# A change to a kernel

A Trainium2 kernel in raw Bass for eight cores. Each change is traced through the code before it is run; then its result is given, and at the end why.

## The inputs

From the reference program:

~~~python
D_MODEL = 1024
BATCH = 16
SEQ = 2048
DEPTH = 1
EPS = 1e-6
POOL_WINDOWS = (2, 4, 8, 16)
N_POOL_GROUPS = len(POOL_WINDOWS)
POOL_WIDTH = D_MODEL // 2
POOL_GC = POOL_WIDTH // N_POOL_GROUPS
HEAD_DIM = 64
N_Q_HEADS = (D_MODEL // 2) // HEAD_DIM
N_KV_HEADS = 2
GROUP = N_Q_HEADS // N_KV_HEADS
ATTN_WIDTH = N_Q_HEADS * HEAD_DIM
KV_WIDTH = N_KV_HEADS * HEAD_DIM
WINDOW = 128
BLOCK = 128
NEG_INF = -1e30
ROPE_THETA = 500000.0
ROT_DIM = HEAD_DIM // 4
N_BRANCHES = 2
GATE_WIDTH = N_BRANCHES * D_MODEL
IN_SPLITS = (POOL_WIDTH, POOL_WIDTH + ATTN_WIDTH, POOL_WIDTH + ATTN_WIDTH + KV_WIDTH,
             POOL_WIDTH + ATTN_WIDTH + 2 * KV_WIDTH)
IN_WIDTH = POOL_WIDTH + ATTN_WIDTH + 2 * KV_WIDTH + GATE_WIDTH
D_FF = 4 * D_MODEL
def setup_inputs(seed: int = 0) -> dict:
    key = jax.random.key(seed)
    ks = jax.random.split(key, 16)
    nrm = jax.random.normal
    f32 = jnp.float32
    def gain(k):
        return 1.0 + 0.1 * nrm(k, (DEPTH, D_MODEL), f32)
    return {
        "x": nrm(ks[0], (BATCH, SEQ, D_MODEL), f32),
        "g_mix_pre": gain(ks[1]),
        "w_in": nrm(ks[2], (DEPTH, D_MODEL, IN_WIDTH), f32) * D_MODEL ** -0.5,
        "b_in": 0.02 * nrm(ks[3], (DEPTH, IN_WIDTH), f32),
        "w_pool": nrm(ks[4], (DEPTH, N_POOL_GROUPS, POOL_GC, POOL_GC), f32) * POOL_GC ** -0.5,
        "pool_scale": 1.0 + 0.1 * nrm(ks[5], (DEPTH, POOL_WIDTH), f32),
        "attn_sinks": 0.5 * nrm(ks[6], (DEPTH, N_Q_HEADS), f32),
        "w_branch_pool": nrm(ks[7], (DEPTH, POOL_WIDTH, D_MODEL), f32) * POOL_WIDTH ** -0.5,
        "w_branch_attn": nrm(ks[8], (DEPTH, ATTN_WIDTH, D_MODEL), f32) * ATTN_WIDTH ** -0.5,
        "w_out": nrm(ks[9], (DEPTH, D_MODEL, D_MODEL), f32) * D_MODEL ** -0.5,
        "g_mix_post": gain(ks[10]),
        "g_mlp_pre": gain(ks[11]),
        "w_up": nrm(ks[12], (DEPTH, D_MODEL, D_FF), f32) * D_MODEL ** -0.5,
        "w_down": nrm(ks[13], (DEPTH, D_FF, D_MODEL), f32) * D_FF ** -0.5,
        "g_mlp_post": gain(ks[14]),
    }
~~~

## The kernel

This version passes the check below. Parts that the changes do not touch are left out, as marked.

~~~python
import contextlib
import numpy as np
import concourse.bass as bass
import concourse.mybir as mybir
from concourse.bass_utils import run_bass_kernel_spmd
F32 = mybir.dt.float32
BF16 = mybir.dt.bfloat16
I32 = mybir.dt.int32
AF = mybir.ActivationFunctionType
ALU = mybir.AluOpType
AX = mybir.AxisListType
NCORES = 8
D = 1024
SEQ = 2048
DFF = 4096
TOK_PER_CORE = 2 * SEQ
T = 512
NT = TOK_PER_CORE // T
LAST = NT - 1
EPS = 1e-6
ROPE_THETA = 500000.0
MAGIC = 12582912.0
FAR = 1e30
ENGINE_EVENTS = (
# ... lines 25 to 28 left out
class Events:
    def __init__(self, known):
        self.known = known
        self.seen = {}
        self.value = {}
        self.sem = {}
    def inc(self, sem, *key, by=1):
        self.value[sem] = self.value.get(sem, 0) + by
        self.seen[(sem,) + key] = (sem, self.value[sem])
        return self.sem[sem], by
    def same(self, sem, *key, as_):
        self.seen[(sem,) + key] = self.seen[as_]
    def ge(self, sem, *key):
        name, value = self.known[(sem,) + key] if self.known is not None else ("c_dve", 1)
        return self.sem[name], value
def build_once(known):
# ... lines 45 to 47 left out
    inc, same, ge = ev.inc, ev.same, ev.ge
    def din(name, shape):
        return nc.dram_tensor(name, shape, F32, kind="ExternalInput").ap()
# ... lines 51 to 66 left out
    y_d = nc.dram_tensor("y", [TOK_PER_CORE, D], F32, kind="ExternalOutput").ap()
    def scratch(name, shape, dt):
        return nc.dram_tensor(name, shape, dt, kind="Internal").ap()
# ... lines 70 to 76 left out
    def at(name, shape, dt, offset):
        n = 4 if dt in (F32, I32) else 2
        for d in shape[1:]:
            n *= d
        end[0] = max(end[0], offset + n)
        return nc.alloc_sbuf_tensor_at(name, shape, dt, offset=offset)
    place = [base]
    def sb(name, shape, dt):
        t = at(name, shape, dt, place[0])
        place[0] = (end[0] + 31) // 32 * 32
        return t
    zone_up = place[0]
    wqkv = sb("wqkv", [128, 8, 768], BF16)
    wu = sb("wu", [128, 8, 512], BF16)
    xin = sb("xin", [128, 2, 1024], F32)
# ... lines 92 to 100 left out
    ptp = sb("ptp", [128, 4, 128], BF16)
    vb = sb("vb", [128, 8, 128], BF16)
    place[0] = zone_up + 65536
    zone_mix = place[0]
    wmix = sb("wmix", [128, 8, 3072], BF16)
    wqkv_f = at("wqkv_f", [128, 8, 768], F32, zone_mix + 6144)
    wu_f = at("wu_f", [128, 8, 512], F32, zone_mix + 5 * 6144)
    zone_dn = zone_mix + 32768
# ... lines 109 to 123 left out
    zone_rl = place[0]
    bqkv = sb("bqkv", [128, 768], F32)
    cost = sb("cost", [128, 16, 8], F32)
    sint = sb("sint", [128, 16, 8], F32)
# ... lines 128 to 162 left out
    pa = es.enter_context(nc.psum_tensor("pa", [128, 1024], F32))
    pb = es.enter_context(nc.psum_tensor("pb", [128, 1024], F32))
    ps = es.enter_context(nc.psum_tensor("ps", [128, 2, 2, 256], F32))
    pt = es.enter_context(nc.psum_tensor("pt", [128, 512], F32))
    pv = es.enter_context(nc.psum_tensor("pv", [128, 512], F32))
    ps_bank = [ps[:, n, :, :].rearrange("p a b -> p (a b)") for n in range(2)]
    bank = [pa[:, 0:512], pa[:, 512:1024], pb[:, 0:512], pb[:, 512:1024], ps_bank[0], ps_bank[1], pt[:], pv[:]]
    def bank16(h):
        return bank[h].bitcast(BF16).rearrange("p (j n) -> p j n", j=8)
    pt16 = bank16(6)
    ps_alt = pa[:, :].rearrange("p (k g n) -> p k g n", k=2, g=2)
    tmpn = gt[:].rearrange("p a b n -> p a (b n)")
    diffs = (diff_even, diff_odd)
    wpoolf = gt[:, 0, 0, :].rearrange("p (g c) -> p g c", g=4)
    for name in ENGINE_EVENTS:
        ev.sem[name] = es.enter_context(nc.semaphore(name))
    dma_events = ["c_gpre", "c_qkv", "c_sink", "c_small", "c_gains", "w_qkv0", "w_qkv1", "w_u", "w_out", "gpost2"]
    dma_events += ["w_mix%d" % f for f in range(8)] + ["cast%d" % c for c in range(16)] + ["wl%d" % c for c in range(16)]
    dma_events += ["xl0", "xl1", "xl2", "xl3", "hst0", "hst1", "rl0", "rl1", "xs0", "xs1", "hs0", "hs1", "xb0", "xb1", "xb2", "ys0", "ys1", "ys2"]
    dma_events += ["ht%d" % n for n in range(12)] + ["h2t%d" % n for n in range(8)]
    for name in dma_events:
        ev.sem[name] = es.enter_context(nc.semaphore("d_" + name))
    PRE, POST, MLP, FF = range(4)
    def stat(kind, t, b, n):
        c = ((kind * 2 + t % 2) * 4 + b) * 4 + n
        return stats[:, c:c + 1]
    NM, SUM, REC = range(3)
    def small(hs, n):
        return att[:, hs % 2, n, :]
    def of_half(t8, h):
        return t8.rearrange("p (kv h g) -> p h kv g", kv=2, h=2)[:, h, :, :]
    def normed(a, hs):
        return ("pn_first" if a == 0 else "pn", a, hs)
    def block(a, hs):
        return (a % 4) * 4 + hs // 2
    def rows(n, b):
        r0 = n * T + b * 128
        return slice(r0, r0 + 128)
    def x_buffer(n, b):
        return xres[:, b % 2, :] if n < 2 and b >= 2 else xin[:, b % 2, :]
    def x_loaded(n, b):
        return "xl%d" % (b if n < 2 else b % 2)
    def score_bank(a, hs):
        return 0 if a == 0 and hs % 2 == 1 else 4
    def scores_of(a, hs):
        return ps_alt if score_bank(a, hs) == 0 else ps
    def score_part(a, hs, c0, c1):
        return scores_of(a, hs)[:, :, :, c0:c1].rearrange("p a b n -> p (a b) n")
    def key_columns(gb):
        return slice((15 - gb) * 128, (16 - gb) * 128)
    def h_bank(n, b):
        return (4, 5, 7, 6)[b] if n == 0 else 2
    def in_bank(n, c):
        return 2 + c % 2 if n == 0 else 4 + c % 2
    def wo_pair(t, b):
        return 0 if t < LAST - 1 or (b + LAST - t) % 2 == 0 else 2
    def sync_program(sp):
        def const(out, in_, sem, key=""):
            with nc.allow_non_contiguous_dma(reason="small constant load"):
                sp.dma_start(out=out, in_=in_).then_inc(*inc(sem, key, by=16))
        def load_x(n, b):
            if n == 1 or n == 2 and b < 2:
                sp.wait_ge(*ge("h", n - 1, b))
            elif n >= 2:
                sp.wait_ge(*ge("h", *divmod(n * 4 + b - 2, 4)))
            sp.dma_start(out=x_buffer(n, b), in_=x_d[rows(n, b), :]).then_inc(*inc(x_loaded(n, b), n, b, by=16))
        def norm_out(n, b):
            sp.wait_ge(*ge("h", n, b))
            sp.dma_start(out=h_d[rows(n, b), :], in_=htok[:, b % 2, :]).then_inc(*inc("hst%d" % (b % 2), n, b, by=16))
            if n * 4 + b + 2 < NT * 4:
                load_x(*divmod(n * 4 + b + 2, 4))
        def norm_back(n, b):
            sp.wait_ge(*ge("hst%d" % (b % 2), n, b))
            if n >= 3 and b == 0:
                sp.wait_ge(*ge("ga_mm", n - 3, 7))
            s = n % 3
            sp.dma_start_transpose(out=hT[:, s, :, b * 128:(b + 1) * 128], in_=h_d[rows(n, b), :]).then_inc(
                *inc("ht%d" % (s * 4 + b), n, b, by=16))
        def load_res(t, b):
            if t > 0 or b >= 2:
                before = divmod(t * 4 + b - 2, 4)
                sp.wait_ge(*ge("xs%d" % (b % 2), *before))
                sp.wait_ge(*ge("h2", *before))
            else:
                sp.wait_ge(*ge("h", 1, 2 + b))
            sp.dma_start(out=xres[:, b % 2, :], in_=x_d[rows(t, b), :]).then_inc(*inc("rl%d" % (b % 2), t, b, by=16))
        def store_x1(t, b):
            sp.wait_ge(*ge("x1", t, b))
            sp.dma_start(out=x1_d[rows(t, b), :], in_=xres[:, b % 2, :]).then_inc(*inc("xs%d" % (b % 2), t, b, by=16))
        def store_h2(t, b):
            sp.wait_ge(*ge("h2", t, b))
            sp.dma_start(out=h2_d[rows(t, b), :], in_=h2b[:, b % 2, :]).then_inc(*inc("hs%d" % (b % 2), t, b, by=16))
        def load_up(c):
            sp.wait_ge(*ge("cast%d" % c, 1))
            sp.dma_start(out=wup[:, 4 * c:4 * c + 4, :, :].rearrange("p j k n -> p j (k n)"),
                         in_=s_wup[4 * c:4 * c + 4].rearrange("j p n -> p j n")).then_inc(*inc("wl%d" % c, by=16))
        def load_dn(c):
            sp.wait_ge(*ge("cast%d" % (8 + c), 1))
            sp.dma_start(out=wdn[:, 4 * c:4 * c + 4, :],
                         in_=s_wdn[4 * c:4 * c + 4].rearrange("j p n -> p j n")).then_inc(*inc("wl%d" % (8 + c), by=16))
        def load_h2T(t):
            for b in range(4):
                sp.wait_ge(*ge("hs%d" % (b % 2), t, b))
                sp.dma_start_transpose(out=h2T[:, t % 2, :, b * 128:(b + 1) * 128], in_=h2_d[rows(t, b), :]).then_inc(
                    *inc("h2t%d" % ((t % 2) * 4 + b), t, by=16))
        load_x(0, 0)
        const(gpre[:], g_mix_pre.partition_broadcast(128), "c_gpre")
        for half in range(2):
            sp.dma_start(out=wqkv_f[:, half * 4:half * 4 + 4, :], in_=w_qkv[:, half * 4:half * 4 + 4, :]).then_inc(*inc("w_qkv%d" % half, by=16))
        load_x(0, 1)
        const(bqkv[:], b_qkv.partition_broadcast(128), "c_qkv")
        const(sink8[:], attn_sinks.partition_broadcast(128), "c_sink")
        load_x(0, 2)
        load_x(0, 3)
        sp.dma_start(out=wu_f[:], in_=w_u).then_inc(*inc("w_u", by=16))
        const(bug[:], b_ug, "c_small", "bug")
        const(pscale[:], pool_scale, "c_small", "pscale")
        const(wpoolf, w_pool, "c_small")
        for b in range(4):
            load_x(1, b)
        for b in range(2):
            load_x(2, b)
        for b in range(2):
            load_res(0, b)
        const(gpost[:], g_mix_post.partition_broadcast(128), "c_gains", "post")
        const(gpre2[:], g_mlp_pre.partition_broadcast(128), "c_gains")
        for t in range(-1, NT):
            if t == LAST:
                store_h2(t - 1, 1)
                load_res(t - 1, 3)
                store_x1(t - 1, 2)
            if t >= 1:
                store_x1(t - 1, 3)
                store_h2(t - 1, 2)
# ... lines 297 to 347 left out
        sp.dma_start(out=gpost2[:], in_=g_mlp_post.partition_broadcast(128)).then_inc(*inc("gpost2", by=16))
# ... lines 349 to 368 left out
            for b in range(4):
                n = t * 4 + b
                if t == LAST and b == 3:
                    for half in range(2):
                        cols = slice(half * 512, (half + 1) * 512)
                        sp.wait_ge(*ge("y_last", half))
                        sp.dma_start(out=y_d[rows(t, b), cols], in_=xb[:, n % 3, cols]).then_inc(*inc("ys%d" % (n % 3), n, by=16))
                    break
                sp.wait_ge(*ge("y", t, b))
                sp.dma_start(out=y_d[rows(t, b), :], in_=xb[:, n % 3, :]).then_inc(*inc("ys%d" % (n % 3), n, by=16))
                if n + 3 < NT * 4:
                    load_xb(*divmod(n + 3, 4))
        for n in range(NT * 4 - 3, NT * 4):
            sp.wait_ge(*ge("ys%d" % (n % 3), n))
    def tensor_program(pe):
        freed_by = {}
        def take(h, *released):
            if h in freed_by:
                pe.wait_ge(*ge(*freed_by[h]))
            freed_by[h] = released
        def qkv(n, b):
            take(2, "qkvp", n, b, 2)
            take(3, "qkvp", n, b, 2)
            pe.wait_ge(*(ge("hTc", n, b) if n < 2 else ge("ht%d" % (n % 3 * 4 + b), n, b)))
            for k in range(8):
                if n == 0 and b == 0 and k % 4 == 0:
                    pe.wait_ge(*ge("c_dve", "wqkv", k // 4))
                lhsT = hT[:, n % 3, k, b * 128:(b + 1) * 128]
                pe.matmul(pb[:, 0:512], lhsT=lhsT, rhs=wqkv[:, k, 0:512], start=k == 0, stop=k == 7)
                m = pe.matmul(pb[:, 512:768], lhsT=lhsT, rhs=wqkv[:, k, 512:768], start=k == 0, stop=k == 7)
            m.then_inc(*inc("qkv_mm", n, b))
        def h_transposes(n, b):
            h = h_bank(n, b)
            take(h, "hTc", n, b)
            pe.wait_ge(*ge("h", n, b))
            for k in range(8):
                m = pe.transpose(bank16(h)[:, k, :], htok[:, b % 2, k * 128:(k + 1) * 128], ident[:])
            m.then_inc(*inc("h_tr", n, b))
        def qk_transposes(n, b):
            take(6, "qkev", n, b, 1)
            pe.wait_ge(*ge("rope", n, b, 3))
            pe.wait_ge(*ge("qkvp", n, b, 2))
            for g in range(5):
                m = pe.transpose(pt16[:, g, :], qkb[:, b % 2, g * 128:(g + 1) * 128], ident[:])
            m.then_inc(*inc("qk_tr", n, b))
        def pool_in(n, c):
            take(in_bank(n, c), "u", n, c)
            if c == 0:
                for b in range(1, 4):
                    pe.wait_ge(*(ge("hTc", n, b) if n < 2 else ge("ht%d" % (n % 3 * 4 + b), n, b)))
                if n == 0:
                    pe.wait_ge(*ge("c_dve", "wu"))
            for k in range(8):
                m = pe.matmul(bank[in_bank(n, c)], lhsT=wu[:, k, c * 128:(c + 1) * 128], rhs=hT[:, n % 3, k, :], start=k == 0, stop=k == 7)
            m.then_inc(*inc("u_mm", n, c))
        def fuse(fo):
            take(0, "fused", fo)
            if fo == 0:
                pe.wait_ge(*ge("c_dve", "wpool"))
            for g in range(4):
                m = pe.matmul(bank[0][:, g * 128:(g + 1) * 128], lhsT=wpool[:, g, :],
                              rhs=wmix[:, fo, 2048 + g * 128:2048 + (g + 1) * 128], start=True, stop=True)
            m.then_inc(*inc("fuse_mm", fo))
        def scores(a, hs):
            tb, h = divmod(hs, 2)
            gb = block(a, hs)
            f = score_bank(a, hs)
            take(f, "ex", a, hs, 3)
            take(f + 1, "ex", a, hs, 3)
            s = scores_of(a, hs)
            pe.wait_ge(*ge("qkev", a, tb, 1))
            for g2 in range(2):
                for kv in range(2):
                    r0 = kv * 64
                    lhsT = qT[r0:r0 + 64, tb, 2 * h + g2, :]
                    if gb > 0:
                        m = pe.matmul(s[:, kv, g2, :], lhsT=lhsT, rhs=kT[r0:r0 + 64, (15 - gb) * 128:(17 - gb) * 128],
                                      start=True, stop=True, tile_position=(r0, 0))
                    else:
# ... lines 448 to 451 left out
        def prob_transposes(a, hs):
            take(6, "ptm", a, hs, 1)
            pe.wait_ge(*ge(*normed(a, hs)))
            for j in range(4):
                m = pe.transpose(pt16[:, j, :], pn[:, j, :], ident[:])
            m.then_inc(*inc("pt_mm", a, hs))
        def values(a, hs):
            h = hs % 2
            gb = block(a, hs)
            take(7, "yat", a, hs)
            pe.wait_ge(*ge("ptm", a, hs, 1))
            parts = ([(ptp, (gb - 1) % 8)] if gb > 0 else []) + [(ptc, gb % 8)]
            for n, (probs, ks) in enumerate(parts):
                for kv in range(2):
                    r0 = kv * 64
                    m = pe.matmul(pv[r0:r0 + 64, h * 256:(h + 1) * 256], lhsT=vb[:, ks, r0:r0 + 64],
                                  rhs=probs[:, 2 * kv:2 * kv + 2, :].rearrange("p j q -> p (j q)"),
                                  start=n == 0, stop=n == len(parts) - 1, tile_position=(0, r0))
                    if n == len(parts) - 1:
                        m.then_inc(*inc("pv_mm", a, hs) if kv == 1 else inc("pv_mm", a, hs, 0))
        def gate(t, fo, i):
            name = ("gp", "ga")[i]
            take(2 + i, name, t, fo)
            if t == 0 and i == (1 if fo < 2 else 0):
                pe.wait_ge(*ge("w_mix%d" % fo))
            for k in range(8):
                c0 = (k * 2 + i) * 128
                m = pe.matmul(bank[2 + i], lhsT=wmix[:, fo, c0:c0 + 128], rhs=hT[:, t % 3, k, :], start=k == 0, stop=k == 7)
            m.then_inc(*inc(name + "_mm", t, fo))
        def branch(t, fo, i):
            name = ("bp_mm", "ba_mm")[i]
            take(i, "t12", t, fo, i)
            if fo == 0 and i == 0:
                pe.wait_ge(*ge("diff", t, 3))
# ... lines 486 to 494 left out
        def mix_out(t, b):
            f = wo_pair(t, b)
            two = pa if f == 0 else pb
            take(f, "mixn", t, b)
            take(f + 1, "mixn", t, b)
            if t == 0 and b == 0:
                pe.wait_ge(*ge("w_out", 4))
            for k in range(8):
                if b == 0:
                    pe.wait_ge(*ge("merged", t, k))
                lhsT = merged[:, k, b * 128:(b + 1) * 128]
                pe.matmul(two[:, 0:512], lhsT=lhsT, rhs=wout[:, k, 0:512], start=k == 0, stop=k == 7)
                m = pe.matmul(two[:, 512:1024], lhsT=lhsT, rhs=wout[:, k, 512:1024], start=k == 0, stop=k == 7)
            m.then_inc(*inc("wo_mm", t, b))
        pe.wait_ge(*ge("c_dve", "ident"))
        h_transposes(0, 0)
        qkv(0, 0)
        h_transposes(0, 1)
        qkv(0, 1)
        qk_transposes(0, 0)
        scores(0, 0)
        h_transposes(0, 2)
        qk_transposes(0, 1)
        scores(0, 1)
        qkv(0, 2)
        h_transposes(0, 3)
        qkv(0, 3)
        qk_transposes(0, 2)
        prob_transposes(0, 0)
# ... lines 524 to 614 left out
    def scalar_program(sc):
        def pre_square(n, b):
            sc.wait_ge(*ge(x_loaded(n, b), n, b))
            if n > 0 or b >= 2:
                before = divmod(n * 4 + b - 2, 4)
                sc.wait_ge(*(ge("h_tr", *before) if before[0] < 2 else ge("hst%d" % (b % 2), *before)))
            sc.activation(out=htok[:, b % 2, :], in_=x_buffer(n, b), func=AF.Square, scale=1.0 / 32.0,
                          accum_out=stat(PRE, n, b, 0)).then_inc(*inc("presq", n, b))
        def copy_hT(n, b):
            sc.wait_ge(*ge("h_tr", n, b))
            sc.copy(out=hT[:, n, :, b * 128:(b + 1) * 128], in_=bank16(h_bank(n, b))).then_inc(*inc("hTc", n, b))
        def pool_in(n, c):
            sc.wait_ge(*ge("u_mm", n, c))
            if n > 0:
                sc.wait_ge(*ge("diff", n - 1, c))
                sc.wait_ge(*ge("halo", n - 1))
            sc.activation(out=up[:, c, 16:528], in_=bank[in_bank(n, c)], func=AF.Identity, bias=bug[:, c:c + 1]).then_inc(*inc("u", n, c))
        def qk_evict(n, b):
            gb = (n % 4) * 4 + b
            sc.wait_ge(*ge("qk_tr", n, b))
            if n > 0:
                sc.wait_ge(*ge("s_mm", n - 1, 2 * b + 1, 1))
            sc.activation(out=qT[:, b, :, :], in_=pt16[:, 0:4, :], func=AF.Copy, scale=-0.125).then_inc(*inc("qkev", n, b, 0))
            sc.copy(out=kT[:, key_columns(gb)], in_=pt16[:, 4, :]).then_inc(*inc("qkev", n, b, 1))
        def gate(t, fo, i):
            name = ("gp", "ga")[i]
            sc.wait_ge(*ge(name + "_mm", t, fo))
            if fo >= 2:
                sc.wait_ge(*ge("merged", t, fo - 2))
            elif t > 0:
                sc.wait_ge(*ge("x1", t - 1, 2 + fo))
            sc.activation(out=gt[:, fo % 2, i, :], in_=bank[2 + i], func=AF.Tanh, scale=0.5,
                          bias=bug[:, 4 + i * 8 + fo:5 + i * 8 + fo]).then_inc(*inc(name, t, fo))
        def exps(a, hs):
            sc.wait_ge(*ge("nm", a, hs))
            if a > 0 or hs > 0:
                sc.wait_ge(*ge(*normed(*divmod(a * 8 + hs - 1, 8))))
            for j in range(4):
                sc.activation(out=prob[:, j, 0:129], in_=score_part(a, hs, 0, 129)[:, j, :], func=AF.Exp, scale=-1.0,
                              bias=small(hs, NM)[:, j:j + 1], accum_out=small(hs, SUM)[:, j:j + 1]).then_inc(*inc("ex", a, hs, j))
        def prob_norm(a, hs):
            sc.wait_ge(*ge("rec", a, hs))
            sc.wait_ge(*ge("pt_mm", *divmod(a * 8 + hs - 1, 8)))
            for j in range(4):
                m = sc.activation(out=pn[:, j, :], in_=prob[:, j, 0:128], func=AF.Copy, scale=small(hs, REC)[:, j:j + 1])
            m.then_inc(*inc("pn", a, hs))
        def values(a, hs):
            tb, h = divmod(hs, 2)
            sc.wait_ge(*ge("pv_mm", a, hs))
            if a >= 2 and hs == 0:
                sc.wait_ge(*ge("ba_mm", a - 2, 7))
            sc.copy(out=yattn[:, a % 2, 2 * h:2 * h + 2, tb * 128:(tb + 1) * 128],
                    in_=pv[:, h * 256:(h + 1) * 256].rearrange("p (g q) -> p g q", g=2)).then_inc(*inc("yat", a, hs))
        def fuse(fo):
            sc.wait_ge(*ge("fuse_mm", fo))
            sc.copy(out=wmix[:, fo, 2048:2560], in_=bank[0]).then_inc(*inc("fused", fo))
        def post_square(t, b):
            sc.wait_ge(*ge("wo_mm", t, b))
            if b >= 2:
                sc.wait_ge(*ge("x1", t, b - 2))
            two = pa if wo_pair(t, b) == 0 else pb
            sc.activation(out=tmpn[:, b % 2, :], in_=two[:, :], func=AF.Square, scale=1.0 / 32.0,
                          accum_out=stat(POST, t, b, 0)).then_inc(*inc("postsq", t, b))
        def x1_square(t, b):
            sc.wait_ge(*ge("x1", t, b))
            if t > 0 or b >= 2:
                sc.wait_ge(*ge("hs%d" % (b % 2), *divmod(t * 4 + b - 2, 4)))
            sc.activation(out=h2b[:, b % 2, :], in_=xres[:, b % 2, :], func=AF.Square, scale=1.0 / 32.0,
                          accum_out=stat(MLP, t, b, 0)).then_inc(*inc("x1sq", t, b))
# ... lines 684 to 687 left out
        pre_square(0, 1)
        sc.wait_ge(*ge("c_dve", "ang"))
        sc.wait_ge(*ge("c_act", "first"))
        sc.activation(out=sint[:], in_=ang[:, 0, :, :], func=AF.Sin).then_inc(*inc("c_act", "sint"))
# ... lines 692 to 704 left out
        pre_square(1, 1)
        sc.wait_ge(*ge("c_dve", "consts"))
        for c in range(4):
            pool_in(0, c)
        qk_evict(0, 3)
        for t in range(-1, NT):
            a, n = t + 1, t + 2
            for fo in range(8):
# ... lines 713 to 731 left out
                if t == 0 and fo in SQUARES_2:
                    pre_square(2, SQUARES_2[fo])
                if t > 0 or t == 0 and fo >= 2:
                    gate(t, fo, 0)
                if t == 0:
                    fuse(fo)
                if 0 < a < NT and fo > 0:
                    exps(a, fo)
                if t > 0 or t == 0 and fo >= 2:
                    gate(t, fo, 1)
                if 0 < a < NT:
# ... lines 743 to 764 left out
        for t in range(NT):
# ... lines 766 to 776 left out
            for b in range(4):
# ... lines 778 to 784 left out
                sc.wait_ge(*ge("dn_mm", t, b))
                if t > 0 or b >= 2:
                    sc.wait_ge(*ge("y", *divmod(t * 4 + b - 2, 4)))
                else:
                    sc.wait_ge(*ge("x1", LAST, 2 + b))
                two = pa if b % 2 == 0 else pb
                sc.activation(out=tmp2[:, b % 2, :], in_=two[:, :], func=AF.Square, scale=1.0 / 32.0,
                              accum_out=stat(FF, t, b, 0)).then_inc(*inc("ffsq", t, b))
    def vector_program(ve):
        step = [0]
        def after(m):
            step[0] += 1
            m.then_inc(*inc("c_dve", step[0]))
            ve.wait_ge(*ge("c_dve", step[0]))
            return ("c_dve", step[0])
        def norm(n, b):
            ve.wait_ge(*ge("rs", PRE, n, b))
            if n == 0 and b == 0:
                ve.wait_ge(*ge("c_gpre", ""))
            ve.scalar_tensor_tensor(out=htok[:, b % 2, :], in0=x_buffer(n, b), scalar=stat(PRE, n, b, 2), in1=gpre[:],
                                    op0=ALU.mult, op1=ALU.mult).then_inc(*inc("h", n, b))
        def qkv(n, b):
            gb = (n % 4) * 4 + b
            ve.wait_ge(*ge("qkv_mm", n, b))
            if n == 0 and b == 0:
                ve.wait_ge(*ge("c_qkv", ""))
            if n >= 2:
                ve.wait_ge(*(ge("pv_mm", n - 2, 2 * b + 3) if b < 3 else ge("pv_mm", n - 1, 1)))
            ve.tensor_tensor(out=vb[:, gb % 8, :], in0=pb[:, 640:768], in1=bqkv[:, 640:768], op=ALU.add).then_inc(*inc("qkvp", n, b, 0))
            if n > 0 or b >= 2:
                before = divmod(n * 4 + b - 2, 4)
                ve.wait_ge(*ge("rope", *before, 3))
                ve.wait_ge(*ge("qk_tr", *before))
            heads = pb[:, 0:640].rearrange("p (h d) -> p h d", h=10)
            bias = bqkv[:, 0:640].rearrange("p (h d) -> p h d", h=10)
            ve.tensor_tensor(out=qkrot[:, b % 2, :, :], in0=heads[:, :, 0:16], in1=bias[:, :, 0:16],
                             op=ALU.add).then_inc(*inc("qkvp", n, b, 1))
            ve.tensor_tensor(out=qkb[:, b % 2, :].rearrange("p (h d) -> p h d", h=10)[:, :, 16:64], in0=heads[:, :, 16:64],
                             in1=bias[:, :, 16:64], op=ALU.add).then_inc(*inc("qkvp", n, b, 2))
        def score_max(a, hs):
            ve.wait_ge(*ge("s_mm", a, hs, 0))
            ve.wait_ge(*ge("s_mm", a, hs, 1))
            ve.tensor_scalar(out=scores_of(a, hs)[:, :, :, 128:129].rearrange("p a b n -> p a (b n)"), in0=of_half(sink8[:], hs % 2),
                             scalar1=-1.0, scalar2=None, op0=ALU.mult).then_inc(*inc("sk", a, hs))
            mask = maskp_i[:, 1:128].unsqueeze(1).broadcast_to([128, 4, 127])
            data = score_part(a, hs, 129, 256) if block(a, hs) > 0 else far[:].unsqueeze(1).broadcast_to([128, 4, 127])
            ve.copy_predicated(out=score_part(a, hs, 1, 128), mask=mask, data=data).then_inc(*inc("cp", a, hs))
            ve.wait_ge(*ge("cp", a, hs))
            ve.wait_ge(*ge("sk", a, hs))
            ve.tensor_reduce(out=small(hs, NM), in_=score_part(a, hs, 0, 129), axis=AX.X, op=ALU.min).then_inc(*inc("nm", a, hs))
        def prob_parts(a, hs):
            ve.wait_ge(*ge("pt_mm", a, hs))
            if a > 0 or hs > 0:
                ve.wait_ge(*ge("pv_mm", *divmod(a * 8 + hs - 1, 8)))
            ve.tensor_tensor(out=ptp[:], in0=pt16[:, 0:4, :], in1=maskp[:].unsqueeze(1).broadcast_to([128, 4, 128]),
                             op=ALU.mult).then_inc(*inc("ptm", a, hs, 0))
            ve.tensor_tensor(out=ptc[:], in0=pt16[:, 0:4, :], in1=maskc[:].unsqueeze(1).broadcast_to([128, 4, 128]),
                             op=ALU.mult).then_inc(*inc("ptm", a, hs, 1))
        def denominators(a, hs):
            ve.wait_ge(*ge("ex", a, hs, 3))
            ve.reciprocal(out=small(hs, REC), in_=small(hs, SUM)).then_inc(*inc("rec", a, hs))
        def merge(t, fo):
            for i, (gate, mm) in enumerate((("gp", "bp_mm"), ("ga", "ba_mm"))):
                ve.wait_ge(*ge(gate, t, fo))
                ve.wait_ge(*ge(mm, t, fo))
                g = gt[:, fo % 2, i, :]
                ve.scalar_tensor_tensor(out=g, in0=g, scalar=1.0, in1=bank[i], op0=ALU.add, op1=ALU.mult).then_inc(*inc("t12", t, fo, i))
        def post_gain(t, b):
            two = pa if wo_pair(t, b) == 0 else pb
            ve.wait_ge(*ge("postsq", t, b))
            if t == 0 and b == 0:
                ve.wait_ge(*ge("c_gains", ""))
            ve.tensor_tensor(out=tmpn[:, b % 2, :], in0=two[:, :], in1=gpost[:], op=ALU.mult).then_inc(*inc("mixn", t, b))
        def residual(t, b):
            ve.wait_ge(*ge("rs", POST, t, b))
            ve.wait_ge(*ge("mixn", t, b))
            ve.wait_ge(*ge("rl%d" % (b % 2), t, b))
            ve.scalar_tensor_tensor(out=xres[:, b % 2, :], in0=tmpn[:, b % 2, :], scalar=stat(POST, t, b, 2), in1=xres[:, b % 2, :],
                                    op0=ALU.mult, op1=ALU.add).then_inc(*inc("x1", t, b))
        def mlp_norm(t, b):
            ve.wait_ge(*ge("rs", MLP, t, b))
            ve.scalar_tensor_tensor(out=h2b[:, b % 2, :], in0=xres[:, b % 2, :], scalar=stat(MLP, t, b, 2), in1=gpre2[:],
                                    op0=ALU.mult, op1=ALU.mult).then_inc(*inc("h2", t, b))
        def last_block():
# ... lines 869 to 876 left out
            for half in range(2):
                cols = slice(half * 512, (half + 1) * 512)
                ve.wait_ge(*ge("ffn", LAST, 3, half))
                ve.scalar_tensor_tensor(out=xb[:, n % 3, cols], in0=tmp2[:, 1, cols], scalar=stat(FF, LAST, 3, 2), in1=xb[:, n % 3, cols],
                                        op0=ALU.mult, op1=ALU.add).then_inc(*inc("y_last", half))
        def pool_diff(a, gi):
            w = 2 ** (gi + 1)
# ... lines 884 to 889 left out
                                        op0=ALU.mult, op1=ALU.subtract)
            if a % 4 != 0:
                m.then_inc(*inc("diff", a, gi))
                return
            m.then_inc(*inc("win_d", a, gi, 0))
            ve.tensor_tensor(out=tmpc[:, 0:15], in0=cur[:, 16:31], in1=invc[:, gi, 0:15], op=ALU.mult).then_inc(*inc("win_d", a, gi, 1))
            ve.wait_ge(*ge("win_d", a, gi, 1))
            ve.tensor_tensor(out=diffT[:, gi, 0:15], in0=tmpc[:, 0:15], in1=up[:, gi, 16:31], op=ALU.subtract).then_inc(*inc("diff", a, gi))
            ve.wait_ge(*ge("diff", a, gi))
        after(ve.memset(far[:], FAR))
        ve.wait_ge(*ge("c_pool", "ident"))
        same("c_dve", "ident", as_=after(ve.tensor_copy(out=ident[:], in_=identf)))
        ve.wait_ge(*ge("c_pool", "pos"))
        after(ve.tensor_copy(out=posf, in_=posi))
        for n in range(8):
            inv_freq = float(np.float32(ROPE_THETA) ** np.float32(-(2.0 * n) / 16.0))
            after(ve.tensor_scalar(out=ang[:, 0, :, n], in0=posf, scalar1=inv_freq, scalar2=None, op0=ALU.mult))
        after(ve.tensor_scalar(out=ang[:, 1, :, :], in0=ang[:, 0, :, :], scalar1=float(np.pi / 2), scalar2=None, op0=ALU.add))
        c1 = 6.28125
        c2 = float(2.0 * np.pi - 6.28125)
        norm(0, 0)
        ve.wait_ge(*ge("w_qkv0"))
        same("c_dve", "wqkv", 0, as_=after(ve.tensor_copy(out=wqkv[:, 0:4, :], in_=wqkv_f[:, 0:4, :])))
        after(ve.tensor_scalar(out=angk, in0=ang, scalar1=float(1.0 / (2.0 * np.pi)), scalar2=MAGIC, op0=ALU.mult, op1=ALU.add))
        after(ve.tensor_scalar(out=angk, in0=angk, scalar1=-MAGIC, scalar2=None, op0=ALU.add))
        after(ve.scalar_tensor_tensor(out=ang, in0=angk, scalar=-c1, in1=ang, op0=ALU.mult, op1=ALU.add))
        after(ve.scalar_tensor_tensor(out=ang, in0=angk, scalar=-c2, in1=ang, op0=ALU.mult, op1=ALU.add))
        same("c_dve", "ang", as_=after(ve.tensor_scalar(out=ang, in0=ang, scalar1=3.1415925, scalar2=-3.1415925,
                                                        op0=ALU.min, op1=ALU.max)))
        ve.wait_ge(*ge("w_qkv1"))
        same("c_dve", "wqkv", 1, as_=after(ve.tensor_copy(out=wqkv[:, 4:8, :], in_=wqkv_f[:, 4:8, :])))
        ve.wait_ge(*ge("c_pool", "mask"))
        after(ve.tensor_copy(out=maskp_i[:], in_=maskf[:, 0, :]))
        after(ve.tensor_copy(out=maskp[:], in_=maskf[:, 1, :]))
        after(ve.tensor_scalar(out=maskc[:], in0=maskp[:], scalar1=-1.0, scalar2=1.0, op0=ALU.mult, op1=ALU.add))
        ve.wait_ge(*ge("c_act", "sint"))
        same("c_dve", "nsin", as_=after(ve.tensor_scalar(out=nsin[:], in0=sint[:], scalar1=-1.0, scalar2=None, op0=ALU.mult)))
        norm(0, 1)
        qkv(0, 0)
        norm(0, 2)
        qkv(0, 1)
        ve.wait_ge(*ge("c_sink", ""))
        score_max(0, 0)
        norm(0, 3)
        denominators(0, 0)
        qkv(0, 2)
        ve.wait_ge(*ge("c_pool", "inv"))
        for gi in range(4):
            after(ve.tensor_copy(out=invc[:, gi, :], in_=invi))
        for gi in range(4):
            after(ve.tensor_scalar(out=invc[:, gi, :], in0=invc[:, gi, :], scalar1=float(2 ** (gi + 1)), scalar2=None, op0=ALU.min))
        after(ve.reciprocal(out=invc[:], in_=invc[:]))
        ve.wait_ge(*ge("w_u"))
        same("c_dve", "wu", as_=after(ve.tensor_copy(out=wu[:], in_=wu_f[:])))
        ve.wait_ge(*ge("c_small", ""))
        same("c_dve", "wpool", as_=after(ve.tensor_tensor(out=wpool[:], in0=wpoolf, in1=pscale[:].unsqueeze(2).broadcast_to([128, 4, 128]),
                                                          op=ALU.mult)))
        same("c_dve", "consts", as_=after(ve.tensor_scalar(out=bug[:, 4:20], in0=bug[:, 4:20], scalar1=0.5, scalar2=None, op0=ALU.mult)))
        qkv(0, 3)
        score_max(0, 1)
        prob_parts(0, 0)
        norm(1, 0)
        denominators(0, 1)
        for t in range(-1, NT):
            a, n = t + 1, t + 2
            for fo in range(8):
                if t >= 0 and fo > 0:
                    merge(t, fo - 1)
                if a < NT and (t >= 0 or fo > 1):
                    score_max(a, fo)
                if fo == 0 and t > 0:
                    post_gain(t - 1, 3)
                if fo == 0 and t == LAST:
                    mlp_norm(t - 1, 1)
                    residual(t - 1, 2)
                if a < NT and fo > (1 if t < 0 else 0):
                    prob_parts(a, fo - 1)
                if t < 0 and fo in NORMS_1:
                    norm(*NORMS_1[fo])
                if t < 0 and fo > 1:
                    denominators(0, fo)
                if t < 0 and fo % 2 == 1:
                    qkv(1, fo // 2)
                if t < 0 and fo in FIRST_DIFF_AT:
                    pool_diff(a, FIRST_DIFF_AT[fo])
                if 0 < a < NT and fo > 0 and fo in DIFF_AT:
                    pool_diff(a, DIFF_AT[fo])
                if t == LAST and fo == 1:
                    residual(t - 1, 3)
                if fo == 2 and t > 0:
                    mlp_norm(t - 1, 2)
                if t == 0 and fo in NORMS_2:
                    norm(2, NORMS_2[fo])
                if fo == (5 if t < LAST else 4) and t > 0:
                    mlp_norm(t - 1, 3)
                if 0 < a < NT:
                    denominators(a, fo)
                if fo == 0 and 0 < t < LAST:
                    residual(t - 1, 3)
                if fo == 0 and 0 < a < NT:
                    pool_diff(a, DIFF_AT[fo])
            if t >= 0:
                merge(t, 7)
            for b in range(4):
                if 0 <= t < LAST - 1 and b > 1:
                    mlp_norm(t, b - 2)
                if 0 <= t < NT - 3 and b >= 1:
                    norm(t + 3, b - 1)
                if 0 <= t < LAST and b > 0:
                    post_gain(t, b - 1)
                if n < NT and t >= 0:
                    qkv(n, b)
                if a < NT and b == 0:
                    prob_parts(a, 7)
# ... lines 1004 to 1009 left out
                if 0 <= t < NT - 3 and b == 3:
                    norm(t + 3, 3)
        for t in range(NT):
            for j in range(32):
# ... lines 1014 to 1023 left out
            for b in range(4):
                two = pa if b % 2 == 0 else pb
                if t == LAST and b == 3:
                    last_block()
                    break
                ve.wait_ge(*ge("rs", FF, t, b))
                if t == 0 and b == 0:
                    ve.wait_ge(*ge("gpost2"))
                ve.scalar_tensor_tensor(out=tmp2[:, b % 2, :], in0=two[:, :], scalar=stat(FF, t, b, 2), in1=gpost2[:],
                                        op0=ALU.mult, op1=ALU.mult).then_inc(*inc("ffn", t, b))
    WIN_FIRST = (0, 1, 1, 0)
    WIN_LAST = (0, 0, 1, 1)
    WIN_AT = {0: ((0, 0),), 1: ((1, 0), (1, 1)), 2: ((2, 0), (2, 1)), 3: ((2, 2),), 4: ((3, 0), (3, 1)), 5: ((3, 2),), 6: ((3, 3),)}
    FIRST_GATES = {2: 0, 4: 1}
    SQUARES_1 = {1: (1, 2), 3: (1, 3)}
    NORMS_1 = {1: (1, 1), 2: (1, 2), 4: (1, 3)}
    DIFF_AT = {0: 0, 1: 1, 3: 2, 6: 3}
    FIRST_DIFF_AT = {1: 0, 2: 1, 4: 2, 7: 3}
    SQUARES_2 = {1: 0, 2: 1, 4: 2, 5: 3}
    NORMS_2 = {2: 0, 3: 1, 5: 2, 6: 3}
    def pool_program(po):
        def root(kind, t, b, sq, eps):
            po.wait_ge(*ge(sq, t, b))
            po.tensor_scalar(out=stat(kind, t, b, 1), in0=stat(kind, t, b, 0), scalar1=eps, scalar2=None,
                             op0=ALU.add).then_inc(*inc("rs", kind, t, b, "sum"))
            po.wait_ge(*ge("rs", kind, t, b, "sum"))
            po.tensor_tensor(out=stat(kind, t, b, 2), in0=stat(kind, t, b, 1), in1=mhalf[:], op=ALU.pow).then_inc(*inc("rs", kind, t, b))
        def rope(n, b):
            gb = (n % 4) * 4 + b
            q = b % 2
            rot, ra, rb = qkrot[:, q, :, :], ropea[:, q, :, :], ropeb[:, q, :, :]
            po.wait_ge(*ge("qkvp", n, b, 1))
            po.tensor_tensor(out=ra.rearrange("p h (two d) -> p (h two) d", two=2), in0=rot.rearrange("p h (two d) -> p (h two) d", two=2),
                             in1=cost[:, gb, :].unsqueeze(1).broadcast_to([128, 20, 8]), op=ALU.mult).then_inc(*inc("rope", n, b, 0))
            po.tensor_tensor(out=rb[:, :, 0:8], in0=rot[:, :, 8:16], in1=nsin[:, gb, :].unsqueeze(1).broadcast_to([128, 10, 8]),
                             op=ALU.mult).then_inc(*inc("rope", n, b, 1))
            po.tensor_tensor(out=rb[:, :, 8:16], in0=rot[:, :, 0:8], in1=sint[:, gb, :].unsqueeze(1).broadcast_to([128, 10, 8]),
                             op=ALU.mult).then_inc(*inc("rope", n, b, 2))
            po.wait_ge(*ge("rope", n, b, 2))
            if n > 0 or b >= 2:
                po.wait_ge(*ge("qk_tr", *divmod(n * 4 + b - 2, 4)))
            po.tensor_tensor(out=qkb[:, q, :].rearrange("p (h d) -> p h d", h=10)[:, :, 0:16], in0=ra, in1=rb,
                             op=ALU.add).then_inc(*inc("rope", n, b, 3))
        def window(a, gi, st):
            src = up[:, gi, :] if st == 0 else ptmp[:, (WIN_FIRST[gi] + st - 1) % 2, :]
# ... lines 1069 to 1079 left out
            if gi > 0 and st <= 1:
                po.wait_ge(*ge("diff", a, gi - 1))
            po.tensor_tensor(out=dst[:, lo:528], in0=src[:, lo:528], in1=src[:, lo - sh:528 - sh], op=ALU.add).then_inc(
                *inc("win", a, gi, st))
        def halo(a):
            for gi in range(4):
                po.wait_ge(*ge("diff", a, gi))
            if a % 4 != 3:
                po.tensor_copy(out=up[:, :, 0:16], in_=up[:, :, 512:528]).then_inc(*inc("halo", a))
            else:
                po.memset(up[:, :, 0:16], 0.0).then_inc(*inc("halo", a))
        def prob_norm(a, hs):
            po.wait_ge(*ge("rec", a, hs))
            if a > 0 or hs > 0:
                po.wait_ge(*ge("pt_mm", *divmod(a * 8 + hs - 1, 8)))
            po.tensor_tensor(out=pn[:], in0=prob[:, :, 0:128], in1=small(hs, REC).unsqueeze(2).broadcast_to([128, 4, 128]),
                             op=ALU.mult).then_inc(*inc("pn_first", a, hs))
        def merge(t, fo):
            po.wait_ge(*ge("t12", t, fo, 1))
            if t > 0 and fo == 0:
                po.wait_ge(*ge("wo_mm", t - 1, 3))
            po.tensor_tensor(out=merged[:, fo, :], in0=gt[:, fo % 2, 0, :], in1=gt[:, fo % 2, 1, :], op=ALU.add).then_inc(*inc("merged", t, fo))
        def cast_mix(f):
            if f in (1, 5):
                po.wait_ge(*ge("c_dve", *(("wqkv", 1) if f == 1 else ("wu",))))
            po.dma_start(out=wmix[:, f, :], in_=w_mix[f]).then_inc(*inc("w_mix%d" % f, by=16))
        def cast_mlp(c):
            src, dst = (w_up, s_wup) if c < 16 else (w_down, s_wdn)
            c0 = (c % 16) * 2
            po.dma_start(out=dst[c0:c0 + 2], in_=src[c0:c0 + 2]).then_inc(*inc("cast%d" % (c // 2), c % 2, by=16))
# ... lines 1110 to 1124 left out
        cast_mix(0)
        po.wait_ge(*ge("c_dve", "nsin"))
        po.wait_ge(*ge("c_act", "cost"))
        rope(0, 0)
# ... lines 1129 to 1188 left out
        for t in range(NT):
            for b in range(4):
                if t == LAST and b == 3:
                    po.wait_ge(*ge("ffsq", t, b, 0))
                    po.tensor_scalar(out=stat(FF, t, b, 1), in0=stat(FF, t, b, 0), scalar1=EPS, scalar2=None, op0=ALU.add).then_inc(
                        *inc("rs", FF, t, b, "first"))
                    po.wait_ge(*ge("rs", FF, t, b, "first"))
                    po.wait_ge(*ge("ffsq", t, b, 1))
                    po.tensor_tensor(out=stat(FF, t, b, 0), in0=stat(FF, t, b, 1), in1=stat(FF, t, b, 3), op=ALU.add).then_inc(
                        *inc("rs", FF, t, b, "sum"))
                    po.wait_ge(*ge("rs", FF, t, b, "sum"))
# ... lines 1200 to 1204 left out
                po.wait_ge(*ge("xb%d" % (n % 3), t, b))
                po.tensor_tensor(out=xb[:, n % 3, :], in0=xb[:, n % 3, :], in1=tmp2[:, b % 2, :], op=ALU.add).then_inc(*inc("y", t, b))
    sync_program(nc.sync)
    tensor_program(nc.tensor)
# ... lines 1209 to 1213 left out
def build_program():
    counts = build_once(None)[1]
    return build_once(counts)[0]
_CACHE = {}
# ... lines 1218 to 1222 left out
    def qkv_columns(w):
        r = w.shape[0]
        q = w[:, 512:1024].reshape(r, 2, 4, 64).transpose(0, 2, 1, 3).reshape(r, 512)
        return np.concatenate([q, w[:, 1024:1280]], axis=1)
# ... lines 1227 to 1257 left out
~~~

## The check

Each version is built for the chip and then run in the instruction-level simulator with its race detector on. The run must end, and the outputs must be finite and agree with the reference within bounds. A version can fail by a data race, a semaphore race, a deadlock, NaN or inf, wrong values, a read of memory that it has not written, or a refusal by the build. The simulator fills memory that was never written with NaN and refuses most reads of bytes that still belong to an earlier tile. The race detector takes semaphore waits and drains, with what follows from them, as order. Queue order serves between TensorE's matmuls and transposes, except in the row-tile case below; on another engine it does not order a compute instruction's write after an earlier compute instruction's read, whatever the distance. It also counts as data races, when nothing orders them, two engines on one PSUM bank and 32-partition quadrant, reads included; two matmuls from different row tiles of one tiling mode into one bank and quadrant; and two Pool instructions in which different Q7 cores both read or both write the same 16 partitions, the cores being counted from each operand's start partition. A wait on an engine's compute instruction covers its earlier compute instructions. Most reads of SBUF or PSUM bytes last written under another tensor's name are refused, padding included.

## Change 1, to the kernel above

~~~diff
--- before.py
+++ after.py
@@ -212,6 +212,8 @@
         return slice((15 - gb) * 128, (16 - gb) * 128)
     def h_bank(n, b):
         return (4, 5, 7, 6)[b] if n == 0 else 2
+    def qkv_pair(n, b):
+        return 0 if (n, b) == (0, 1) else 2
     def in_bank(n, c):
         return 2 + c % 2 if n == 0 else 4 + c % 2
     def wo_pair(t, b):
@@ -270,8 +272,10 @@
         for half in range(2):
             sp.dma_start(out=wqkv_f[:, half * 4:half * 4 + 4, :], in_=w_qkv[:, half * 4:half * 4 + 4, :]).then_inc(*inc("w_qkv%d" % half, by=16))
         load_x(0, 1)
+        sp.wait_ge(*ge("w_qkv0"))
         const(bqkv[:], b_qkv.partition_broadcast(128), "c_qkv")
         const(sink8[:], attn_sinks.partition_broadcast(128), "c_sink")
+        sp.wait_ge(*ge("w_qkv1"))
         load_x(0, 2)
         load_x(0, 3)
         sp.dma_start(out=wu_f[:], in_=w_u).then_inc(*inc("w_u", by=16))
@@ -387,15 +391,17 @@
                 pe.wait_ge(*ge(*freed_by[h]))
             freed_by[h] = released
         def qkv(n, b):
-            take(2, "qkvp", n, b, 2)
-            take(3, "qkvp", n, b, 2)
+            f = qkv_pair(n, b)
+            two = pa if f == 0 else pb
+            take(f, "qkvp", n, b, 2)
+            take(f + 1, "qkvp", n, b, 2)
             pe.wait_ge(*(ge("hTc", n, b) if n < 2 else ge("ht%d" % (n % 3 * 4 + b), n, b)))
             for k in range(8):
                 if n == 0 and b == 0 and k % 4 == 0:
                     pe.wait_ge(*ge("c_dve", "wqkv", k // 4))
                 lhsT = hT[:, n % 3, k, b * 128:(b + 1) * 128]
-                pe.matmul(pb[:, 0:512], lhsT=lhsT, rhs=wqkv[:, k, 0:512], start=k == 0, stop=k == 7)
-                m = pe.matmul(pb[:, 512:768], lhsT=lhsT, rhs=wqkv[:, k, 512:768], start=k == 0, stop=k == 7)
+                pe.matmul(two[:, 0:512], lhsT=lhsT, rhs=wqkv[:, k, 0:512], start=k == 0, stop=k == 7)
+                m = pe.matmul(two[:, 512:768], lhsT=lhsT, rhs=wqkv[:, k, 512:768], start=k == 0, stop=k == 7)
             m.then_inc(*inc("qkv_mm", n, b))
         def h_transposes(n, b):
             h = h_bank(n, b)
@@ -805,17 +811,18 @@
                                     op0=ALU.mult, op1=ALU.mult).then_inc(*inc("h", n, b))
         def qkv(n, b):
             gb = (n % 4) * 4 + b
+            two = pa if qkv_pair(n, b) == 0 else pb
             ve.wait_ge(*ge("qkv_mm", n, b))
             if n == 0 and b == 0:
                 ve.wait_ge(*ge("c_qkv", ""))
             if n >= 2:
                 ve.wait_ge(*(ge("pv_mm", n - 2, 2 * b + 3) if b < 3 else ge("pv_mm", n - 1, 1)))
-            ve.tensor_tensor(out=vb[:, gb % 8, :], in0=pb[:, 640:768], in1=bqkv[:, 640:768], op=ALU.add).then_inc(*inc("qkvp", n, b, 0))
+            ve.tensor_tensor(out=vb[:, gb % 8, :], in0=two[:, 640:768], in1=bqkv[:, 640:768], op=ALU.add).then_inc(*inc("qkvp", n, b, 0))
             if n > 0 or b >= 2:
                 before = divmod(n * 4 + b - 2, 4)
                 ve.wait_ge(*ge("rope", *before, 3))
                 ve.wait_ge(*ge("qk_tr", *before))
-            heads = pb[:, 0:640].rearrange("p (h d) -> p h d", h=10)
+            heads = two[:, 0:640].rearrange("p (h d) -> p h d", h=10)
             bias = bqkv[:, 0:640].rearrange("p (h d) -> p h d", h=10)
             ve.tensor_tensor(out=qkrot[:, b % 2, :, :], in0=heads[:, :, 0:16], in1=bias[:, :, 0:16],
                              op=ALU.add).then_inc(*inc("qkvp", n, b, 1))
@@ -908,39 +915,39 @@
         c1 = 6.28125
         c2 = float(2.0 * np.pi - 6.28125)
         norm(0, 0)
-        ve.wait_ge(*ge("w_qkv0"))
-        same("c_dve", "wqkv", 0, as_=after(ve.tensor_copy(out=wqkv[:, 0:4, :], in_=wqkv_f[:, 0:4, :])))
         after(ve.tensor_scalar(out=angk, in0=ang, scalar1=float(1.0 / (2.0 * np.pi)), scalar2=MAGIC, op0=ALU.mult, op1=ALU.add))
         after(ve.tensor_scalar(out=angk, in0=angk, scalar1=-MAGIC, scalar2=None, op0=ALU.add))
         after(ve.scalar_tensor_tensor(out=ang, in0=angk, scalar=-c1, in1=ang, op0=ALU.mult, op1=ALU.add))
         after(ve.scalar_tensor_tensor(out=ang, in0=angk, scalar=-c2, in1=ang, op0=ALU.mult, op1=ALU.add))
         same("c_dve", "ang", as_=after(ve.tensor_scalar(out=ang, in0=ang, scalar1=3.1415925, scalar2=-3.1415925,
                                                         op0=ALU.min, op1=ALU.max)))
+        ve.wait_ge(*ge("w_qkv0"))
+        same("c_dve", "wqkv", 0, as_=after(ve.tensor_copy(out=wqkv[:, 0:4, :], in_=wqkv_f[:, 0:4, :])))
         ve.wait_ge(*ge("w_qkv1"))
         same("c_dve", "wqkv", 1, as_=after(ve.tensor_copy(out=wqkv[:, 4:8, :], in_=wqkv_f[:, 4:8, :])))
+        norm(0, 1)
         ve.wait_ge(*ge("c_pool", "mask"))
         after(ve.tensor_copy(out=maskp_i[:], in_=maskf[:, 0, :]))
         after(ve.tensor_copy(out=maskp[:], in_=maskf[:, 1, :]))
         after(ve.tensor_scalar(out=maskc[:], in0=maskp[:], scalar1=-1.0, scalar2=1.0, op0=ALU.mult, op1=ALU.add))
         ve.wait_ge(*ge("c_act", "sint"))
         same("c_dve", "nsin", as_=after(ve.tensor_scalar(out=nsin[:], in0=sint[:], scalar1=-1.0, scalar2=None, op0=ALU.mult)))
-        norm(0, 1)
         qkv(0, 0)
         norm(0, 2)
-        qkv(0, 1)
-        ve.wait_ge(*ge("c_sink", ""))
-        score_max(0, 0)
-        norm(0, 3)
-        denominators(0, 0)
-        qkv(0, 2)
         ve.wait_ge(*ge("c_pool", "inv"))
         for gi in range(4):
             after(ve.tensor_copy(out=invc[:, gi, :], in_=invi))
         for gi in range(4):
             after(ve.tensor_scalar(out=invc[:, gi, :], in0=invc[:, gi, :], scalar1=float(2 ** (gi + 1)), scalar2=None, op0=ALU.min))
         after(ve.reciprocal(out=invc[:], in_=invc[:]))
+        qkv(0, 1)
+        ve.wait_ge(*ge("c_sink", ""))
+        score_max(0, 0)
+        norm(0, 3)
+        denominators(0, 0)
         ve.wait_ge(*ge("w_u"))
         same("c_dve", "wu", as_=after(ve.tensor_copy(out=wu[:], in_=wu_f[:])))
+        qkv(0, 2)
         ve.wait_ge(*ge("c_small", ""))
         same("c_dve", "wpool", as_=after(ve.tensor_tensor(out=wpool[:], in0=wpoolf, in1=pscale[:].unsqueeze(2).broadcast_to([128, 4, 128]),
                                                           op=ALU.mult)))
@@ -955,7 +962,7 @@
             for fo in range(8):
                 if t >= 0 and fo > 0:
                     merge(t, fo - 1)
-                if a < NT and (t >= 0 or fo > 1):
+                if 0 < a < NT:
                     score_max(a, fo)
                 if fo == 0 and t > 0:
                     post_gain(t - 1, 3)
@@ -964,10 +971,12 @@
                     residual(t - 1, 2)
                 if a < NT and fo > (1 if t < 0 else 0):
                     prob_parts(a, fo - 1)
+                if t < 0 and fo > 1:
+                    denominators(0, fo)
+                if t < 0 and 0 < fo < 7:
+                    score_max(0, fo + 1)
                 if t < 0 and fo in NORMS_1:
                     norm(*NORMS_1[fo])
-                if t < 0 and fo > 1:
-                    denominators(0, fo)
                 if t < 0 and fo % 2 == 1:
                     qkv(1, fo // 2)
                 if t < 0 and fo in FIRST_DIFF_AT:
~~~

### Trace

1. The diff, hunk by hunk.
- `qkv_pair`: 0 (`pa`, banks 0 and 1) for (0,1), else 2 (`pb`).
- `sync_program`: adds SP waits on `w_qkv0` before `c_qkv` and on `w_qkv1` before `load_x(0, 2)`.
- TensorE `qkv`: `take(f)`, `take(f + 1)`, and matmuls into `two`.
- VectorE `qkv`: reads `two`.
- VectorE preamble: angle reduction goes ahead of the first `wqkv` copy; `norm(0, 1)` ahead of the mask; the `invc` block ahead of `qkv(0, 1)`; the `wu` copy ahead of `qkv(0, 2)`.
- VectorE loop, t = -1: `score_max(0, fo + 1)` at fo = 1..6, with `denominators(0, fo)` ahead of `norm`.

2. Is `pa` free for `qkv(0, 1)`, and safe afterwards? The printed PE prefix is `h_transposes(0,0)` bank 4, `qkv(0,0)` banks 2 and 3, `h_transposes(0,1)` bank 5, then `qkv(0,1)` banks 0 and 1. No earlier printed instruction uses 0 or 1. Next, `scores(0,0)` uses 4 and 5, and `scores(0,1)` uses 0 and 1, because `score_bank` returns 0 for a = 0 with odd hs. Its `take(0)` finds `("qkvp", 0, 1, 2)`, and waits for VectorE's third read of `pa`. That increment covers the two earlier reads. `qkv(0,2)` finds `("qkvp", 0, 0, 2)` on banks 2 and 3, again the true last reader. Both sides select the bank by the same function, and `ps_alt` is a view of `pa`, so the tensor name does not change. `two[:, 640:768]` lies in bank 1, inside the written columns 512:768. Closed.

3. Do stale bits in bank 0 matter to `scores(0, 1)`? Its printed matmuls have `start=True`; the Trainium skill's page on PSUM says such a first matmul clears the written bits over the bank and quadrants and overwrites. Block 0's branch is left out and also unchanged. For block 0, `data` is `far`, so columns 129:256 are not read by `score_max`. No fault shown.

4. Can the SP waits block? `w_qkv0` and `w_qkv1` are issued by SP just before, with nothing ahead of them but `load_x(0,0)` and `c_gpre`, neither of which waits. Each semaphore gets one increment of 16, and the lookup without a key matches `inc("w_qkv%d" % half, by=16)`. `load_x(0,1)` is issued before the first new wait. Closed.

5. `wqkv` copies after the angle ops. The keys `("c_dve","wqkv",0)` and `1` are rebound by `same` to the new step numbers. `cast_mix(1)` overwrites `wqkv_f` only after `wqkv, 1`, and the copy of half 0 still precedes that step. ACT's `ang` wait is met sooner. Closed.

6. Does `norm(0, 1)` before `nsin` close a cycle? It needs `rs PRE 0 1` from Pool and `presq 0 1` from ACT. ACT issues `pre_square(0, 1)` before `sc.wait_ge(*ge("c_dve", "ang"))`. Pool waits for `nsin` and then runs `rope(0, 0)`, which needs `qkvp 0 0 1`. In the passing order VectorE ran `norm(0,1)` before `qkv(0,0)`, so Pool's root for (0,1) must precede `rope(0,0)`. The printed lines from `cast_mix(0)` to `rope(0, 0)` hold only two waits, hence the root lies before `cast_mix(0)`, ahead of the `nsin` wait. No named `c_dve` step now after `norm(0,1)` can gate it: `nsin` is later on Pool, and `ident`, `ang` and both `wqkv` steps are still earlier on VectorE. Closed.

7. Could `norm(0, 1)` overwrite mask data not yet copied? `htok[:, 1, :]` is already written by `pre_square(0, 1)`, which ACT runs with no wait on the mask copies, so sharing would have raced before. Closed.

8. Is `c_pool inv` available before `qkv(0, 1)`? VectorE now waits there; Pool's `rope(0,1)` needs `qkvp 0 1 1`. If Pool produced `inv` after `rope(0,1)`, this would be a cycle. The producer is in left-out lines. It needs no data from the attention path, and other `c_pool` constants (`ident`, `pos`, `mask`) come before `cast_mix(0)`. This stays a residual risk, with no printed line showing a fault. The `invc` arithmetic keeps its `after` chain.

9. `wu` copy before `qkv(0, 2)`: `w_u` is a plain load on SP with no compute dependence, and `cast_mix(5)` still waits for `wu`. It now follows `denominators(0,0)`, which waited on `ex 0 0 3`. `wpool` and `consts` are still after `qkv(0,2)`. Closed.

10. Loop coverage. Before the loop: `score_max` 0 and 1, `prob_parts` 0, `denominators` 0 and 1. fo = 1: `score_max(0,2)`, `norm(1,1)`, `qkv(1,0)`. fo = 2: `prob_parts(0,1)`, `denominators(0,2)`, `score_max(0,3)`, `norm(1,2)`. fo = 6: `prob_parts(0,5)`, `denominators(0,6)`, `score_max(0,7)`. fo = 7: `prob_parts(0,6)`, `denominators(0,7)`, `qkv(1,3)`. Heads 2..7 are each served once. For t ≥ 0, `0 < a < NT` equals the old condition.

11. Slot reuse in `att`, two slots by hs parity. `score_max(0,3)` writes NM slot 1, last read by `exps(0,1)`; `denominators(0,1)` waited on `ex 0 1 3`. `score_max(0,2)` writes slot 0 after `denominators(0,0)`. `exps(0,3)` writes SUM slot 1, read by `denominators(0,1)`; `nm 0 3` comes from an instruction after that reciprocal on a strict FIFO, and also ACT waits `normed(0,2)`, which follows `rec 0 2`. REC slot 0, written by `denominators(0,2)`, was read by Pool's norm of head 0; `prob_parts(0,1)` ahead of it waited on `pt_mm 0 1`, itself behind `normed(0,0)`. Closed.

12. Banks of the early maximum: head fo + 1 sits in the other pair from head fo, and `denominators(0,fo)` has already waited for the exponentials of fo at fo ≥ 2. PE refills a pair only after `ex` of its previous head, whose inputs follow the VectorE reduce. Closed.

13. Can the early maximum deadlock? At fo = 1 VectorE waits `s_mm 0 2` before `norm(1,1)` and `qkv(1,0)`. `scores(0,2)` itself needs `qkev 0 1 1` and `ex 0 0 3`, both independent of those. At fo = 2, `ex 0 2 3` needs `nm 0 2` and the norm of head 1, whose `rec 0 1` is before the loop. So the data form no cycle. The queue places of `scores(0,2)` on PE and `exps(0,2)` on ACT are in left-out lines; placing them behind `h_transposes(1,1)` or `copy_hT(1,2)` would close one. Nothing printed says so.

14. Weighing: no printed line gives a race, wrong bank or missing producer. The riskiest new access is the use of `pa` by `qkv(0,1)`, closed by `take(f, "qkvp", n, b, 2)`. The remaining exposure is deadlock through the earlier waits on `inv`, `s_mm` and `ex`. The forecast is a pass, with deadlock the leading alternative.

Verdict before the run: it passes the check (chance of passing: 70 in 100).

### Result

The version passed the check.

## Why change 1 passed

A near version deadlocked:

~~~text
DeadlockException: Deadlock detected!
simulate(): machine quiescent with 5 timeline(s) still parked — deadlock:
  Core 0: PE waits for ACT, ACT waits for PE.
  Core 0: PE is stuck at I-869 (EventSemaphore, just before kernel.py:403): ex (Sem121) is 4 and must be >= 8. ACT I-10477 (Activation, kernel.py:659) would add 1, but comes 5 instructions after I-10472, where ACT is stuck; 251 more instructions would add to it.
  Core 0: ACT is stuck at I-10472 (EventSemaphore, just before kernel.py:643): qk_tr (Sem109) is 2 and must be >= 3. PE I-895 (Matmult, kernel.py:418) would add 1, but comes 26 instructions after I-869, where PE is stuck; 29 more instructions would add to it.
[cut]
~~~

From that version to this one:

~~~diff
--- before.py
+++ after.py
@@ -214,5 +214,5 @@
         return (4, 5, 7, 6)[b] if n == 0 else 2
     def qkv_pair(n, b):
-        return 0 if n == 0 and b % 2 else 2
+        return 0 if (n, b) == (0, 1) else 2
     def in_bank(n, c):
         return 2 + c % 2 if n == 0 else 4 + c % 2
~~~

The easiest place to break was the bank choice for `qkv(0, 3)`. PE issues `scores(0, 1)`, `qkv(0, 2)`, `h_transposes(0, 3)`, `qkv(0, 3)`, then `qk_transposes(0, 2)`. `scores(0, 1)` holds banks 0 and 1, released by `ex` 0 1 3, the eighth `ex` increment. The line `return 0 if (n, b) == (0, 1) else 2` keeps `qkv(0, 3)` on banks 2 and 3, whose `take` waits only for `("qkvp", 0, 2, 2)`, while `qkv(0, 1)` uses `pa` before any scores need it.

The near version's `n == 0 and b % 2` also sent `qkv(0, 3)` to `pa`. Its message shows PE at I-869 with `ex` 4, needing 8, and ACT at I-10472 with `qk_tr` 2, needing 3. The third `qk_tr` comes from `qk_transposes(0, 2)`, which PE issues after `qkv(0, 3)`; the missing `ex` counts come after ACT's stuck instruction. Each engine waits for work queued behind the other's wait. The rule comes from the code and the message: a bank's release must not depend on an instruction later in the waiting engine's own queue.

For `qkv(0, 1)` no printed earlier instruction uses `pa`, and `scores(0, 1)` then waits for `qkvp` 0 1 2. Whether silicon behaves likewise was not run.

On a chip. No chip run of this version is shown, and a pass in the simulator leaves that open.

The trace in hindsight. The forecast was right. Step 2 decided it: `qkv(0, 1)` gets free banks and `take` makes `scores(0, 1)` wait for their reader. The trace never followed `qkv(0, 3)`, whose place on `pb` is what the near version shows to matter; step 14 credits `take`, which orders bank reuse but in the near version supplied one wait of the deadlock. Steps 8 and 13 rested on left-out lines: the producer of `inv`, and the places of `scores(0,2)` and `exps(0,2)`. The pass settles both as free of deadlock in the simulator. Step 3 also leaned on matmuls that `scores(0, 1)` does not run: its block is 0, so it takes the left-out branch, while the printed matmuls serve `gb > 0`.

To carry over. When a matmul is moved to another PSUM bank pair, find who releases that pair at each call, and check that this release does not need, through another engine's queue, an instruction that PE issues later.
